# A change to a kernel

A Trainium2 kernel in raw Bass. Each change is traced through the code before it is run; then its result is given, and at the end why.

## The inputs

From the reference program:

~~~python
D_MODEL = 1024
BATCH = 1
SEQ = 256
DEPTH = 4
CHUNK = 64
N_MIXERS = 3
EPS = 1e-6
N_FOX = (DEPTH + 2) // 3
N_S5 = (DEPTH + 1) // 3
N_POOL = DEPTH // 3
FOX_HEADS = 16
FOX_HEAD_DIM = D_MODEL // FOX_HEADS
Q_BLOCK = 128
FOX_IN = 3 * D_MODEL + FOX_HEADS
FORGET_BIAS_CENTER = 3.0
S5_GROUP = 16
S5_GROUPS = D_MODEL // S5_GROUP
S5_STATE = 64
S5_DT_MIN = 1e-3
S5_DT_MAX = 1e-1
POOL_WINDOWS = (2, 4, 8, 16)
POOL_GROUPS = len(POOL_WINDOWS)
POOL_WIDTH = D_MODEL // POOL_GROUPS
D_FF = -(-8 * D_MODEL // (3 * 256)) * 256
F32 = jnp.float32
DEPTH_2 = 2
ROPE_BASE = 10000.0
LN_EPS = 1e-5
NEG = -1e30
RET_HEADS = 4
RET_DIM = 64
RET_W = RET_HEADS * RET_DIM
MLA_HEADS = 8
MLA_NOPE = 64
MLA_ROPE = 32
MLA_V = 64
MLA_Q_RANK = 256
MLA_KV_RANK = 128
MLA_W = MLA_HEADS * MLA_V
MLSTM_HEADS = 4
MLSTM_DIM = 64
MLSTM_W = MLSTM_HEADS * MLSTM_DIM
MLSTM_CONV = 4
MIX_W = RET_W + MLA_W + MLSTM_W
D_IN = sum(IN_SIZES)
D_FF_2 = 2816
N_EXPERTS = 8
TOP_K = 2
D_FF_EXPERT = 3584
def setup_inputs(seed=0):
    out = dict(first_inputs(seed))
    for name, value in second_inputs(seed + 1).items():
        if name != "x":
            out[name + "_2"] = value
    return out
def setup_inputs(seed=0):
    import zlib
    import numpy as np
    out = dict(_drawn_inputs(seed))
    spreads = {}
    factors = {'s5_a_re': 62.792,
     'pool_b': 7.781,
     'ret_gn_w_2': 28.514,
     'mla_q_norm_w_2': 8.0,
     'mla_kv_norm_w_2': 8.0,
     'mlstm_conv_b_2': 8.0,
     'mlstm_b_i_2': 8.0,
     'mlstm_gn_w_2': 8.0,
     'ln1_w_2': 3.332,
     'ln1_b_2': 3.355,
     'ln2_w_2': 3.801,
     'ln2_b_2': 3.406}
    for name, (base, spread) in spreads.items():
        noise = np.random.default_rng([zlib.crc32(name.encode()), seed]).standard_normal(out[name].shape)
        drawn = base * np.exp(spread * noise) if base else spread * noise
        out[name] = jnp.asarray(drawn.astype(out[name].dtype))
    for name, factor in factors.items():
        out[name] = (out[name] * factor).astype(out[name].dtype)
    return out
~~~

## The kernel

This version passes the check below. Parts that the changes do not touch are left out, as marked.

~~~python
from contextlib import ExitStack
import numpy as np
import concourse.bass as bass
from concourse import mybir
P = 128
S = 256
TT = S // P
D = 1024
KD = D // P
DEPTH1 = 4
N_HEADS = 16
HD = 64
D_FF = 2816
# ... lines 14 to 25 left out
NEG = -1e30
RING = 3
PROB_X = 23552
SLOT = 6144
FC = 256
NSUB = FC // P
CAP = 88
EW = 896
ET = EW // P
ET_A = 4
# ... lines 36 to 41 stand in the diff
ALU = mybir.AluOpType
ACT = mybir.ActivationFunctionType
F32 = mybir.dt.float32
BF16 = mybir.dt.bfloat16
# ... lines 46 to 49 left out
def constant_table():
# ... lines 51 to 56 left out
    chunk = np.where(q < (k // 64 + 1) * 64, 0.0, NEG)
    late["mla_mask"] = np.concatenate([chunk, np.zeros((P, P)), chunk], 1)
    up = np.where(q >= k, 0.0, NEG)
# ... lines 60 to 107 left out
    at, out, n = {}, [], 0
    for part in (early, late):
# ... lines 110 to 132 left out
        self.count = {}
# ... lines 134 to 140 left out
    def up(self, name, n=1):
        self.count[name] = self.count.get(name, 0) + n
        return self.value(name)
# ... lines 144 to 146 left out
        reg, adds, before, rounds = self.loops.pop()
# ... lines 148 to 159 left out
def build(nc, inp, table, out):
# ... lines 161 to 163 left out
    with ctx:
        def sb(name, shape, dt=F32):
            return ctx.enter_context(nc.sbuf_tensor(name, shape, dt))
        def sem(name):
            return ctx.enter_context(nc.semaphore(name))
        ring = sb("ring", [P, RING, SLOT])
# ... lines 170 to 177 left out
        arena = sb("arena", [P, ARENA])
# ... lines 179 to 184 left out
        ps = ctx.enter_context(nc.psum_tensor("ps", [P, 8, 512], F32))
# ... lines 186 to 217 left out
        v_rows = cv(TT, D)
# ... lines 219 to 221 left out
        cv = Carve()
        cv(TT, D)
        silu = cv(2, NSUB * S)
        hid = cv(2, NSUB * S)
# ... lines 226 to 237 stand in the diff
        v_g = cv(8, GPT, CK, C5)
        k_all = cv(8, CK, C5)
        uT = cv(8, S)
        b_zip = cv(C5 + G5 * 2 * C5)
        cv.at = 25616
        s5p = cv(12, G5)
        a_re, a_im, dt5, mag, phi_hi, phi_lo, k_re, k_im, t0, t1, t2, t3 = (s5p[:, i, :] for i in range(12))
# ... lines 245 to 273 left out
        rowv = arena[:, 15360:17408].rearrange("p (a n) -> p a n", a=2)
# ... lines 275 to 321 left out
        loaded = [sem(f"slot_loaded{i}") for i in range(RING)]
        released = [sem(f"slot_released{i}") for i in range(RING)]
# ... lines 324 to 328 left out
        x_part = sem("x_quarters_ready")
        z_ready = sem("normalised_rows_ready")
        norm_loaded = sem("norm_vectors_loaded")
        gate_scaled = sem("gate_scaled")
        t_ready = sem("weight_sums_ready")
# ... lines 334 to 340 stand in the diff
        full_dve = sem("psum_full_for_dve")
        drained_act = sem("act_drained_psum")
        drained_dve = sem("dve_drained_psum")
        act_to_dve = sem("act_result_for_dve")
        dve_to_act = sem("dve_result_for_act")
        dve_to_pe = sem("dve_result_for_pe")
        act_step = sem("act_step_done")
        dve_step = sem("dve_step_done")
        gate_full = sem("gate_full")
        up_full = sem("up_full")
        silu_ready = sem("silu_ready")
        hid_ready = sem("hidden_ready")
# ... lines 353 to 369 left out
        rows_loaded = sem("row_vectors_loaded")
# ... lines 371 to 378 left out
        MAGIC = 1.5 * 2.0 ** 23
        PI = 3.1415925
        TWO_PI_HI, TWO_PI_LO = 6.28125, 2 * np.pi - 6.28125
        block = ctx.enter_context(nc.Block())
# ... lines 383 to 390 stand in the diff
            use = [0]
            sp.dma_start(x[:, :, :], inp["x"][0].rearrange("(t p) d -> p t d", p=P)).then_inc(x_loaded, 16)
            sp.dma_start(const[:, :], table[:, 0:n_early]).then_inc(const_loaded, 16)
            def slot_free():
                slot = use[0] % RING
                use[0] += 1
                if use[0] > RING:
                    sp.wait_ge(released[slot], t.up(f"released{slot}"))
                return slot
            def piece(w, c0, n, kt=KD):
                slot = slot_free()
                dst = ring[:, slot, 0:kt * n].rearrange("p (k n) -> p k n", n=n)
                src = w.rearrange("(k p) n -> p k n", p=P)[:, :, c0:c0 + n]
                cuts = [0, (kt + 2) // 3, (2 * kt + 2) // 3, kt] if kt > 2 else None
                if cuts:
                    for a, b in zip(cuts, cuts[1:]):
                        sp.dma_start(dst[:, a:b], src[:, a:b]).then_inc(loaded[slot], 16)
                else:
                    third = n // 4
                    for a, b in ((0, third), (third, 2 * third), (2 * third, n)):
                        sp.dma_start(dst[:, :, a:b], src[:, :, a:b]).then_inc(loaded[slot], 16)
            def chunk(gate, up, down, f0):
                slot = slot_free()
                for i, w in enumerate((gate, up)):
                    sp.dma_start(ring[:, slot, i * 2048:(i + 1) * 2048].rearrange("p (k n) -> p k n", n=FC),
                                 w.rearrange("(k p) n -> p k n", p=P)[:, :, bass.ds(f0, FC)]).then_inc(loaded[slot], 16)
                sp.dma_start(ring[:, slot, 4096:6144].rearrange("p (s n) -> p s n", n=D),
                             down[bass.ds(f0, FC), :].rearrange("(s p) n -> p s n", p=P)).then_inc(loaded[slot], 16)
            def ffn(key):
# ... lines 420 to 425 stand in the diff
                piece(w, 2048, 512)
                for c0 in (0, D, 512, D + 512):
                    piece(w, c0, 512)
                for c0 in (0, 512):
                    piece(inp["fox_w_out"][j], c0, 512)
            def s5():
                piece(inp["s5_w_in"][0], 0, 512)
                piece(inp["s5_w_in"][0], 512, 512)
                sp.wait_ge(taps_done, 1)
                for c0 in (0, D, 512, D + 512):
                    piece(inp["s5_w_glu"][0], c0, 512)
            def pool():
                piece(inp["pool_w"][0].rearrange("g c d -> (g c) d"), 0, S)
# ... lines 439 to 449 stand in the diff
                    piece(w, c0, n)
                piece(inp["mla_w_uq_2"][l], 0, 768, kt=2)
                piece(inp["mla_w_ukv_2"][l], 0, D, kt=1)
# ... lines 453 to 459 stand in the diff
                    for slot in PIECE_SLOTS[j]:
                        sp.wait_ge(released[slot], t.count[f"released{slot}"] + 1)
                else:
                    sp.wait_ge(z_ready, 4 * TT)
            def expert_stretch(gate, up, down, f0, first):
                def place(j):
                    if first:
                        place_free(j)
                    else:
                        sp.wait_ge(ex_released[j], t.up(f"ex_released{j}"))
                for j, (w, kh) in enumerate(((gate, 0), (up, 0), (gate, 1), (up, 1))):
# ... lines 471 to 479 left out
                sp.dma_start(pieces[5][:, 0:2 * D].rearrange("p (s n) -> p s n", n=D),
                             down[bass.ds(f0 + ET_A * P, 2 * P), :].rearrange("(p s) n -> p s n", s=2)).then_inc(ex_loaded[5], 16)
                sp.dma_start(pieces[5][:, 2 * D:3 * D], down[bass.ds(f0 + (ET - 1) * P, P), :]).then_inc(ex_loaded[5], 16)
            def moe_pass(b):
                for e in range(N_EXP):
                    gate, up, down = (inp[k][0, e] for k in ("moe_w_gate_2", "moe_w_up_2", "moe_w_down_2"))
                    done = 0
                    if b == e == 0:
                        expert_stretch(gate, up, down, 0, True)
                        done = 1
# ... lines 490 to 494 left out
            sp.wait_ge(overflow_ready, 1)
# ... lines 496 to 499 left out
            sp.wait_ge(out_ready, 1)
            sp.dma_start(out[0, 0:P, :], x[:, 0, :]).then_inc(out_stored, 16)
            sp.wait_ge(out_stored, 32)
        @block.scalar
        def _(act):
# ... lines 505 to 525 left out
            def then(ins):
                ins.then_inc(act_step, 1)
                act.wait_ge(act_step, t.up("act_step"))
# ... lines 529 to 548 left out
            def ffn(beside=None, fast=True):
                for c in range(N_CH):
                    par = t.count.get("gate_full", 0) % 2
                    t.up("gate_full")
                    act.wait_ge(gate_scaled, t.up("gate_scaled"))
                    g = gu[:, par, 0, :] if fast else silu[:, par, :]
                    act.activation(g, g, ACT.Silu).then_inc(silu_ready, 1)
                    if beside:
                        beside(c)
# ... lines 558 to 688 left out
            def turned_z(base, w, b, l):
                for j in (0, 2):
# ... lines 691 to 695 left out
                    last = drain(ins)
                return last
            def hybrid(l):
# ... lines 699 to 766 left out
                for c in range(4):
                    name, dst = ("ret_gn_w_2", c) if c < 2 else ("mlstm_gn_w_2", 4 + c)
# ... lines 769 to 866 left out
        def _(pe):
            t = Tally()
            use = [0]
            holder = {}
            def take():
                slot = use[0] % RING
                use[0] += 1
                pe.wait_ge(loaded[slot], t.up(f"loaded{slot}", 48))
                return slot
            def claim(*banks):
                for b in banks:
                    if b in holder:
                        pe.wait_ge(*holder.pop(b))
            def to_act(ins, *banks):
                ins.then_inc(full_act, 1)
                tk = (drained_act, t.up("drained_act"))
# ... lines 883 to 885 left out
            def to_dve(ins, *banks):
                ins.then_inc(full_dve, 1)
                tk = (drained_dve, t.up("drained_dve"))
                for b in banks:
                    holder[b] = tk
                return tk
            done_with = []
            def release(slot):
                done_with.append(slot)
            def carry(ins):
                if done_with:
                    ins.then_inc(released[done_with.pop()], 1)
                return ins
            def to_x(ins, part, bank):
                ins.then_inc(full_dve, 1)
                holder[bank] = (x_part, 4 * t.count["ver"] - 7 + part)
# ... lines 902 to 912 left out
            def rows(o, lhs, i, w, c0, n, kt=KD, k0=0, waits=()):
                for k in range(kt):
                    for first, tk in waits:
                        if k == first:
                            pe.wait_ge(*tk)
# ... lines 918 to 938 left out
            def xT_ready(tks):
                for tk in tks[2:]:
                    pe.wait_ge(*tk)
# ... lines 942 to 954 left out
            def scale_cols(b):
                pe.wait_ge(dve_to_pe, t.up("dve_to_pe"))
                claim(b)
                return to_dve(pe.matmul(ps[:, b, 0:S], lhsT=cst("ones"), rhs=r_diag[:, :, :].rearrange("p i n -> p (i n)"),
                                        start=True, stop=True), b)
            def turn_z(base):
                tks = []
                for i in range(TT):
                    pe.wait_ge(z_ready, t.up("z_ready"))
                    for j in range(4):
                        claim(base + j)
                        for kk in range(2):
                            k = 2 * j + kk
                            ins = pe.transpose(ps[:, base + j, (kk * TT + i) * P:(kk * TT + i + 1) * P],
                                               x[:, i, k * P:(k + 1) * P], ident)
                            if k == i == 0:
                                carry(ins)
# ... lines 972 to 978 stand in the diff
                h_par = h_of(t.count["hid_ready"] % 2)
                w = ring[:, slot, 4096:6144].rearrange("p (s n) -> p s n", n=D)
                def one(s, i, h):
                    return pe.matmul(ps[:, 4 + 2 * i + h, :], lhsT=h_par[:, s * S + i * P:s * S + (i + 1) * P],
                                     rhs=w[:, s, h * 512:(h + 1) * 512], start=(c == s == 0),
                                     stop=(c == N_CH - 1 and s == NSUB - 1), skip_group_check=True)
                if c < N_CH - 1:
                    for s in range(NSUB):
                        for i in range(TT):
                            for h in range(2):
                                ins = one(s, i, h)
                    ins.then_inc(released[slot], 1)
                    return
                t.up("ver")
                for h in range(2):
# ... lines 994 to 1003 stand in the diff
                slots = []
                for c in range(N_CH + 1):
                    if c < N_CH:
                        if c >= 4:
                            pe.wait_ge(turned_kept, c - 3)
                        par = (t.up("chunk") - 1) % 2
                        slot = take()
                        slots.append(slot)
                        claim(2 * par, 2 * par + 1)
                        for half, full in ((0, gate_full), (1, up_full)):
                            w = ring[:, slot, half * 2048:(half + 1) * 2048].rearrange("p (k n) -> p k n", n=FC)
                            for s in range(NSUB):
                                ins = feats(ps[:, 2 * par + half, s * S:(s + 1) * S], w, s * P, P, xT,
                                            waits=waits if c == half == s == 0 else ())
                            ins.then_inc(full, 1)
                        if c == 0:
                            scale_cols(4)
                    if c >= 1:
                        pe.wait_ge(hid_ready, t.count["hid_ready"] + 1)
# ... lines 1023 to 1081 stand in the diff
                    slot, w = wslot(512)
                    for i in range(TT):
                        b = 2 * c + i
                        claim(b)
                        to_x(rows(ps[:, b, :], mixT, i, w, 0, 512, waits=waits if b == 0 else ()), b, b)
                    release(slot)
            def fox(j):
# ... lines 1089 to 1091 left out
                to_dve(feats(ps[0:16, 7, 0:S], w, 512, 16, xT, waits=[(0, waits[1]), (4, waits[3])]), 7)
# ... lines 1093 to 1124 left out
                pe.wait_ge(dve_to_pe, t.up("dve_to_pe"))
# ... lines 1126 to 1195 left out
            def s5():
                waits = raw_xT((0, 1, 2, 3))
                for c in range(2):
                    slot, w = wslot(512)
                    for m in range(4):
# ... lines 1201 to 1207 left out
                        if m % 2 == 1:
                            tk = to_dve(ins, b)
# ... lines 1210 to 1213 left out
                for j in range(GPT):
# ... lines 1215 to 1222 left out
                    if j % 2:
                        tk = (to_act, to_dve)[j // 2 % 2](ins, j // 2)
# ... lines 1225 to 1293 left out
            def pool():
# ... lines 1295 to 1298 left out
                for j in range(4):
                    claim(j)
                    mix = cst(f"pool{WINDOWS[j]}")
                    for kk in range(2):
                        k = 2 * j + kk
                        o = ps[:, j, kk * S:(kk + 1) * S]
                        ins = pe.matmul(o, lhsT=xn[:, 0, k * P:(k + 1) * P], rhs=mix[:, 0:S], start=True, stop=False,
                                        skip_group_check=True)
# ... lines 1307 to 1325 left out
            def attend(pairs, scores, v_of, ahead=None, behind=None, bank=lambda h: 6 + h % 2, of_pair=None):
                pt = {}
                for i in range(pairs + 3):
# ... lines 1329 to 1344 left out
                    if i >= 3:
# ... lines 1346 to 1356 left out
                        old_tk, tk = (tk if h else None), to_dve(ins, b)
# ... lines 1358 to 1378 left out
            def hybrid(l, waits):
# ... lines 1380 to 1385 left out
                tk = to_act(ins, 4, 5)
# ... lines 1387 to 1532 left out
                slots = [wslot(512) for _ in range(2)]
# ... lines 1534 to 1564 left out
            def moe_pass(nth):
# ... lines 1566 to 1590 left out
                def sweep(j, kh, b0, frees, full):
# ... lines 1592 to 1594 left out
                    for f in range(ET):
                        w_f = w_pairs[:, :, f // 2, f % 2] if f < ET - 1 else w[:, :, f * P:(f + 1) * P]
                        bank, c0 = b0 + f // ET_A, f % ET_A * CAP
# ... lines 1598 to 1605 left out
                def down(j, s0, n, frees):
                    pe.wait_ge(ex_loaded[j], t.up(f"ex_loaded{j}", EX_LOADS[j]))
                    pe.wait_ge(hid_ready, t.up("hid_ready"))
                    w = pieces[j].rearrange("p (s n) -> p s n", n=D)
                    for m in range(KD):
                        o = ps[:, 4 + m // 4, (m % 4) * CAP:(m % 4 + 1) * CAP]
                        for s in range(n):
                            for h in HALVES:
                                ins = pe.matmul(o[h], lhsT=w[:, s, m * P + h.start:m * P + h.stop],
                                                rhs=hid_e[:, (s0 + s) * CAP:(s0 + s + 1) * CAP], start=False, stop=False,
                                                skip_group_check=True)
                                if m == s == h.start == 0:
                                    ins.then_inc(ex_released[frees], 1)
                    return ins
# ... lines 1620 to 1633 left out
                with pe.Fori(0, N_EXP) as e:
# ... lines 1635 to 1640 left out
                    for b in (4, 5):
                        pe.matmul(ps[:, b, :], lhsT=zeros[0:1, 0:P], rhs=zeros[0:1, :], start=True, stop=False,
                                  skip_group_check=True)
# ... lines 1644 to 1688 left out
            pe.matmul(pos, lhsT=cst("before"), rhs=sel.rearrange("p i e -> p (i e)"), start=True, stop=False,
                      skip_group_check=True)
# ... lines 1691 to 1699 left out
        def _(dve):
            t = Tally()
            def then(ins):
                ins.then_inc(dve_step, 1)
                dve.wait_ge(dve_step, t.up("dve_step"))
# ... lines 1705 to 1707 left out
            def signal(which, n=1):
                signal_op().then_inc(which, n)
            def drain(ins):
                ins.then_inc(drained_dve, 1)
                return t.up("drained_dve")
            def full():
                dve.wait_ge(full_dve, t.up("full_dve"))
            def raw_xT(g, banks, sums=True):
                for j, b in enumerate(banks):
# ... lines 1717 to 1721 left out
                    if sums and j == 1:
                        dve.wait_ge(drained_dve, t.value("drained_dve"))
                        token_sums(early=True)
                if sums:
                    dve.wait_ge(drained_dve, t.value("drained_dve"))
                    token_sums(early=False)
            def token_sums(early):
                (a11, a12), (a21, a22) = xA
                tt = dve.tensor_tensor
                if early:
                    tt(S3, a11, a21, ALU.subtract).then_inc(s_ready, 1)
                    t.up("s_ready")
                    return
                for o, a, b, op in ((S1, a21, a22, ALU.add), (S2, S1, a11, ALU.subtract), (S4, a12, S2, ALU.subtract)):
                    tt(o, a, b, op).then_inc(s_ready, 1)
                    dve.wait_ge(s_ready, t.up("s_ready"))
            def weight_sums(c, nth):
                use = FAST_USE[nth] + c
                slot, par = use % RING, (N_CH * (nth + 1) + c) % 2
                dve.wait_ge(loaded[slot], 48 * (use // RING + 1))
                (b11, b12), (b21, b22) = blocks(slot)
                t3, t2, t4 = (t_sum[:, par, i] for i in range(3))
                tt = dve.tensor_tensor
                then(tt(t3, b22, b12, ALU.subtract))
                then(tt(b12, b12, b11, ALU.subtract))
# ... lines 1747 to 1752 stand in the diff
                for i in range(TT):
                    ins = dve.tensor_scalar(r_diag[:, i, :], ident, small[:, 6 + i:7 + i], None, ALU.mult)
                ins.then_inc(dve_to_pe, 1)
            def scale_cols(b):
                full()
                dve.wait_ge(drained_dve, drain(dve.tensor_copy(r_cols[:, :], ps[:, b, 0:S])))
# ... lines 1759 to 1769 left out
            def add_x(o, src, alpha):
                if alpha is None:
                    return dve.tensor_tensor(o, o, src, ALU.add)
                return dve.scalar_tensor_tensor(out=o, in0=o, scalar=alpha, in1=src, op0=ALU.mult, op1=ALU.add)
# ... lines 1774 to 1776 left out
            def add_down(alpha):
                for h in range(2):
                    for i in range(TT):
                        full()
                        ins = add_x(x[:, i, h * 512:(h + 1) * 512], ps[:, 4 + 2 * i + h, :], alpha)
                        if alpha is None:
                            ins.then_inc(x_part, 1)
                        else:
                            normalise(ins, i, h)
            def ffn_plain(beside):
                scale_cols(4)
                for c in range(N_CH):
                    par = t.count.get("up_full", 0) % 2
                    dve.wait_ge(gate_full, t.count.get("up_full", 0) + 1)
                    dve.tensor_tensor(two(silu[:, par, :]), two(ps[:, 2 * par, :]), r_two, ALU.mult).then_inc(gate_scaled, 1)
                    dve.wait_ge(up_full, t.up("up_full"))
                    then(dve.tensor_tensor(two(hid[:, par, :]), two(ps[:, 2 * par + 1, :]), r_two, ALU.mult))
                    dve.wait_ge(silu_ready, t.up("silu_ready"))
                    dve.tensor_tensor(hid[:, par, :], silu[:, par, :], hid[:, par, :], ALU.mult).then_inc(hid_ready, 1)
# ... lines 1796 to 1802 stand in the diff
                u2, u3, u4 = (u_sum[:, i] for i in range(3))
# ... lines 1804 to 1809 stand in the diff
                        weight_sums(1, nth)
                    dve.wait_ge(gate_full, t.count.get("up_full", 0) + 1)
                    then(dve.tensor_copy(u2, prod(bA, 0)))
                    tt(out(0, 0), u2, prod(bD, 0), ALU.add)
                    then(tt(u2, u2, prod(bA, 1), ALU.add))
                    dve.wait_ge(mid_full, t.up("mid_full"))
                    tt(u3, u2, prod(bB, 0), ALU.add)
                    then(tt(u4, u2, prod(bB, 1), ALU.add))
                    tt(out(1, 1), u3, prod(bB, 1), ALU.add)
                    dve.wait_ge(up_full, t.up("up_full"))
# ... lines 1820 to 1839 stand in the diff
                        full()
                        ins = add_x(x[:, i, c * 512:(c + 1) * 512], ps[:, banks[2 * c + i], :], alpha)
                        if alpha is None:
                            ins.then_inc(x_part, 1)
                        else:
                            normalise(ins, i, c)
            def fox(j):
# ... lines 1847 to 1852 left out
                dve.wait_ge(drained_dve, drain(ins))
# ... lines 1854 to 1869 left out
                dve.tensor_copy(negC[HD:HD + 16, :], negC[0:16, :]).then_inc(dve_to_pe, 1)
# ... lines 1871 to 2021 left out
            def s5():
# ... lines 2023 to 2096 left out
                for c in range(2):
                    for i in range(TT):
                        full()
                        dve.wait_ge(act_to_dve, t.up("act_to_dve"))
                        b = 4 * c + i
                        tt = dve.tensor_tensor
                        dve.wait_ge(drained_dve, drain(tt(glu[:, 2 * c + i, :], glu[:, 2 * c + i, :], ps[:, b, :], ALU.mult)))
                        xs = x[:, i, c * 512:(c + 1) * 512]
# ... lines 2105 to 2120 stand in the diff
                    dve.wait_ge(act_to_dve, t.up("act_to_dve"))
                    then(dve.reciprocal(small[:, 6 + i:7 + i], small[:, 4 + i:5 + i]))
                    dve.tensor_scalar(xn[:, i, :], x[:, i, :], small[:, 6 + i:7 + i], None, ALU.mult).then_inc(dve_to_pe, 1)
                for i in range(TT):
                    ins = dve.tensor_tensor(x[:, i, :], x[:, i, :], rowv[:, 0, :], ALU.add)
# ... lines 2126 to 2132 left out
                dve.wait_ge(drained_dve, t.value("drained_dve"))
                weight_sums(0, 1)
                mix_out(banks=(4, 5, 6, 7))
            dve.memset(zeros[:, :], 0.0).then_inc(hid_ready, 1)
# ... lines 2137 to 2143 left out
            dve.wait_ge(drained_dve, drain(dve.tensor_copy(vec[:, 0:VEC_TOTAL], ps[:, 7, 0:VEC_TOTAL])))
# ... lines 2145 to 2160 left out
            def normalise(ins, i, h):
                dve.wait_ge(drained_dve, drain(ins))
                then(dve.bn_stats(small[:, 36 + 12 * i + 6 * h:42 + 12 * i + 6 * h], x[:, i, h * 512:(h + 1) * 512]))
                if h:
                    dve.bn_aggr(small[:, 60 + 2 * i:62 + 2 * i], small[:, 36 + 12 * i:48 + 12 * i]).then_inc(dve_to_act, 1)
                    dve.wait_ge(act_to_dve, t.up("act_to_dve"))
                    then(dve.reciprocal(small[:, 6 + i:7 + i], small[:, 4 + i:5 + i]))
                    dve.tensor_scalar(x[:, i, :], x[:, i, :], small[:, 60 + 2 * i:61 + 2 * i], small[:, 6 + i:7 + i],
                                      ALU.subtract, ALU.mult).then_inc(z_ready, 1)
# ... lines 2170 to 2193 left out
                def then(ins):
                    ins.then_inc(late_step, 1)
                    dve.wait_ge(late_step, t.up("late_step"))
# ... lines 2197 to 2415 left out
            lg, mx, ixf, oh1, oh2, sel, gate, posm, wgt, dif = (route[:, i] for i in range(10))
# ... lines 2417 to 2455 left out
~~~

## The check

Each version is built for the chip and then run in the instruction-level simulator with its race detector on. The run must end, and the outputs must be finite and agree with the reference within bounds. A version can fail by a data race, a semaphore race, a deadlock, NaN or inf, wrong values, a read of memory that it has not written, or a refusal by the build. The simulator fills memory that was never written with NaN and refuses most reads of bytes that still belong to an earlier tile. The race detector takes semaphore waits and drains, with what follows from them, as order. Queue order serves between TensorE's matmuls and transposes, except in the row-tile case below; on another engine it does not order a compute instruction's write after an earlier compute instruction's read, whatever the distance. It also counts as data races, when nothing orders them, two engines on one PSUM bank and 32-partition quadrant, reads included; two matmuls from different row tiles of one tiling mode into one bank and quadrant; and two Pool instructions in which different Q7 cores both read or both write the same 16 partitions, the cores being counted from each operand's start partition. A wait on an engine's compute instruction covers its earlier compute instructions. Most reads of SBUF or PSUM bytes last written under another tensor's name are refused, padding included.

## Change 1, to the kernel above

~~~diff
--- before.py
+++ after.py
@@ -36,6 +36,11 @@
 ET_B = ET - ET_A
 NCK, CK = 32, 8
 ARENA = 26384
+N_CH = D_FF // FC
+DOWN_LOADS = [range(1)] + [range(a, a + 2) for a in range(1, N_CH, 2)]
+FFN_USE = N_CH + len(DOWN_LOADS)
+HID_SLOT = FFN_USE - 3
+POOL_USE = 8 + N_CH + 6 + FFN_USE
 LATE_AT = 17408
 HALVES = (slice(0, 64), slice(64, 128))
 PASSES = -(-S // CAP)
@@ -226,12 +231,25 @@
         gu = arena[:, cv.at - 4 * NSUB * S:cv.at].rearrange("p (a u n) -> p a u n", a=2, u=2)
         t_sum = cv(2, 3 * 2 * 4 * P).rearrange("p a (t u k n) -> p a t u k n", t=3, u=2, k=4)
         u_sum = cv(3, 2 * P).rearrange("p a (u n) -> p a u n", u=2)
+        t_flat = t_sum.rearrange("p a t u k n -> p a t (u k n)")
+        def h_sum(i, c, n=1):
+            g, k = c // 4, min(4, N_CH - c // 4 * 4)
+            at = 11008 + 12 * P * g + (k * i + c % 4) * P
+            return arena[:, at:at + n * P].rearrange("p (c n) -> p c n", n=P)
         s_sum = arena[:, 13312:15360].rearrange("p (a k n) -> p a k n", a=4, k=4)
         S1, S2, S3, S4 = (s_sum[:, i] for i in range(4))
         xA = [[xT[:, 4 * h:4 * h + 4, i * P:(i + 1) * P] for h in range(2)] for i in range(TT)]
         def blocks(slot):
             w = ring[:, slot, 0:4096].rearrange("p (u k n) -> p u k n", u=2, n=FC)
             return [[w[:, :, 4 * h:4 * h + 4, f * P:(f + 1) * P] for f in range(2)] for h in range(2)]
+        def kept(use0, c, n=1):
+            at = 4096 + c % 4 * NSUB * S
+            return ring[:, (use0 + HID_SLOT + c // 4) % RING, at:at + n * NSUB * S]
+        def down_blocks(slot, n):
+            w = ring[:, slot, 0:n * NSUB * D].rearrange("p (q s n) -> p q s n", q=n, s=NSUB)
+            return [[w[:, :, s, h * 512:(h + 1) * 512] for h in range(2)] for s in range(2)]
+        def down_sums_at(par, n):
+            return (t_flat[:, par, i, 0:512 * n].rearrange("p (q n) -> p q n", n=512) for i in range(3))
         cv = Carve()
         cv(2 * TT * D)
         wT = cv(8, GPT, P)
@@ -334,7 +352,13 @@
         s_ready = sem("token_sums_ready")
         mid_full = sem("middle_products_full")
         prods_read = sem("products_read")
-        FAST_USE = [25, 37, 56, 76]
+        FAST_USE = [8 + N_CH + 6]
+        for between in (1, 8, 9):
+            FAST_USE.append(FAST_USE[-1] + FFN_USE + between)
+        down_full = sem("down_products_full")
+        down_read = sem("down_products_read")
+        sums_used = sem("down_weight_sums_used")
+        h_ready = sem("hidden_sums_ready")
         def x_at(ver):
             return (x_part, 4 * (ver - 1)) if 2 <= ver <= 9 else (x_ready, 1 if ver == 1 else ver - 8)
         full_act = sem("psum_full_for_act")
@@ -383,8 +407,6 @@
         gu1 = inp["ffn_w_gate_up"]
         FFNS = {("a", i): (gu1[i, :, 0:D_FF], gu1[i, :, D_FF:2 * D_FF], inp["ffn_w_down"][i]) for i in range(DEPTH1)}
         FFNS["b"] = (inp["ffn_w_gate_2"][0], inp["ffn_w_up_2"][0], inp["ffn_w_down_2"][0])
-        N_CH = D_FF // FC
-        POOL_USE = 8 + N_CH + 6 + N_CH
         @block.sync
         def _(sp):
             t = Tally()
@@ -420,6 +442,21 @@
                 gate, up, down = FFNS[key]
                 for c in range(N_CH):
                     chunk(gate, up, down, c * FC)
+            def ffn_two(key):
+                gate, up, down = FFNS[key]
+                for c in range(N_CH):
+                    slot = slot_free()
+                    dst = ring[:, slot, 0:4096].rearrange("p (u k n) -> p u k n", u=2, n=FC)
+                    g, u = (w.rearrange("(k p) n -> p k n", p=P)[:, :, c * FC:(c + 1) * FC] for w in (gate, up))
+                    sp.dma_start(dst[:, 0], g).then_inc(loaded[slot], 16)
+                    for k in (0, 4):
+                        sp.dma_start(dst[:, 1, k:k + 4], u[:, k:k + 4]).then_inc(loaded[slot], 16)
+                for cs in DOWN_LOADS:
+                    slot, n = slot_free(), NSUB * len(cs)
+                    dst = ring[:, slot, 0:n * D].rearrange("p (s n) -> p s n", n=D)
+                    w = down[cs[0] * FC:(cs[0] + len(cs)) * FC, :].rearrange("(s p) n -> p s n", p=P)
+                    for a, b, lo, hi in ((0, n // 2, 0, D), (n // 2, n, 0, 512), (n // 2, n, 512, D)):
+                        sp.dma_start(dst[:, a:b, lo:hi], w[:, a:b, lo:hi]).then_inc(loaded[slot], 16)
             def fox(j):
                 w = inp["fox_w_in"][j]
                 piece(w, 2560, 528)
@@ -439,11 +476,11 @@
             fox(0)
             ffn(("a", 0))
             s5()
-            ffn(("a", 1))
+            ffn_two(("a", 1))
             pool()
-            ffn(("a", 2))
+            ffn_two(("a", 2))
             fox(1)
-            ffn(("a", 3))
+            ffn_two(("a", 3))
             def hybrid(l):
                 w = inp["w_in_2"][l]
                 for c0, n in ((0, 512), (512, 512), (1440, 512), (1952, 520), (1024, 416)):
@@ -453,7 +490,7 @@
                 for c0 in (0, 512):
                     piece(inp["w_out_2"][l], c0, 512)
             hybrid(0)
-            ffn("b")
+            ffn_two("b")
             hybrid(1)
             def place_free(j):
                 if j < N_PIECES - 1:
@@ -972,7 +1009,7 @@
                         if i == TT - 1:
                             tks.append((2 * j, (to_act if j % 2 == 0 else to_dve)(ins, base + j)))
                 return tks
-            def down(c, slot, h_of, plain=True):
+            def down(c, slot, h_of):
                 if c == 0:
                     claim(4, 5, 6, 7)
                 pe.wait_ge(hid_ready, t.up("hid_ready"))
@@ -994,10 +1031,7 @@
                     for i in range(TT):
                         for s in range(NSUB):
                             ins = one(s, i, h)
-                        if plain:
-                            to_x(ins, 2 * h + i, 4 + 2 * i + h)
-                        else:
-                            to_dve(ins, 4 + 2 * i + h)
+                        to_x(ins, 2 * h + i, 4 + 2 * i + h)
                 release(slot)
             def ffn_plain(tks, beside):
                 waits = [(0, tks[1]), (4, tks[3])]
@@ -1023,59 +1057,97 @@
                         beside(c)
                         down(c - 1, slots[c - 1], lambda par: hid[:, par, :])
             def ffn(w11, w12, w22, banks=(0, 2, 1, 3), plain=True):
-                bA, bB, bD, bC = banks
                 turn0 = t.count.get("s_ready", 0)
                 t.up("s_ready", 4)
-                slots = []
-                for c in range(N_CH + 1):
-                    if c < N_CH:
-                        par = (t.up("chunk") - 1) % 2
-                        n = t.up("fast") - 1
-                        slot = take()
-                        slots.append(slot)
-                        if c == 0:
-                            for tk in w11:
-                                pe.wait_ge(*tk)
-                        else:
-                            pe.wait_ge(prods_read, n)
-                        (b11, b12), (b21, b22) = blocks(slot)
-                        t3, t2, t4 = (t_sum[:, par, i] for i in range(3))
-                        (a11, a12), (a21, a22) = xA
-                        def product(bank, at, x_of, w_of):
-                            if c == 0 and at == 0:
-                                claim(bank)
-                            for u in range(2):
-                                o = ps[:, bank, at + u * P:at + (u + 1) * P]
-                                for k in range(4):
-                                    for h in HALVES:
-                                        ins = pe.matmul(o[h], lhsT=w_of[:, u, k, h], rhs=x_of[:, k, :], start=(k == 0),
-                                                        stop=(k == 3))
-                                        carry(ins)
-                            return ins
-                        product(bA, 0, a11, b11)
-                        for tk in w12 if c == 0 else ():
+                use0 = use[0]
+                fast0 = t.count.get("fast", 0)
+                sums0 = t.count.get("t_ready", 0)
+                hid0 = t.count["hid_ready"]
+                (a11, a12), (a21, a22) = xA
+                for c in range(N_CH):
+                    par = (t.up("chunk") - 1) % 2
+                    t.up("fast")
+                    slot = take()
+                    bA, bB, bD, bC = banks if c % 2 == 0 else (4, 5, 6, 7)
+                    if c == 0:
+                        for tk in w11:
                             pe.wait_ge(*tk)
-                        product(bD, 0, a12, b21)
-                        pe.wait_ge(t_ready, n + 1)
-                        if c == 0:
-                            pe.wait_ge(s_ready, turn0 + 1)
-                        product(bB, 0, S3, t3)
-                        for tk in w22 if c == 0 else ():
-                            pe.wait_ge(*tk)
-                        product(bC, 0, a22, t4)
-                        if c == 0:
-                            pe.wait_ge(s_ready, turn0 + 3)
-                        product(bA, 2 * P, S2, t2).then_inc(gate_full, 1)
-                        product(bB, 2 * P, S1, b12).then_inc(mid_full, 1)
-                        if c == 0:
-                            pe.wait_ge(s_ready, turn0 + 4)
-                        product(bC, 2 * P, S4, b22).then_inc(up_full, 1)
-                        if c == 0 and plain:
-                            scale_cols(4)
-                    if c >= 1:
-                        down(c - 1, slots[c - 1], lambda par: gu[:, par, 0, :], plain)
-                for b in banks:
-                    holder[b] = (prods_read, t.count["fast"])
+                    elif c >= 2:
+                        pe.wait_ge(prods_read, fast0 + c - 1)
+                    (b11, b12), (b21, b22) = blocks(slot)
+                    t3, t2, t4 = (t_sum[:, par, i] for i in range(3))
+                    def product(bank, at, x_of, w_of):
+                        if c < 2 and at == 0:
+                            claim(bank)
+                        for u in range(2):
+                            o = ps[:, bank, at + u * P:at + (u + 1) * P]
+                            for k in range(4):
+                                for h in HALVES:
+                                    ins = pe.matmul(o[h], lhsT=w_of[:, u, k, h], rhs=x_of[:, k, :], start=(k == 0),
+                                                    stop=(k == 3))
+                                    carry(ins)
+                        return ins
+                    product(bA, 0, a11, b11)
+                    for tk in w12 if c == 0 else ():
+                        pe.wait_ge(*tk)
+                    product(bD, 0, a12, b21)
+                    pe.wait_ge(t_ready, sums0 + c + 1)
+                    if c == 0:
+                        pe.wait_ge(s_ready, turn0 + 1)
+                    product(bB, 0, S3, t3)
+                    for tk in w22 if c == 0 else ():
+                        pe.wait_ge(*tk)
+                    product(bC, 0, a22, t4)
+                    if c == 0:
+                        pe.wait_ge(s_ready, turn0 + 3)
+                    product(bA, 2 * P, S2, t2).then_inc(gate_full, 1)
+                    product(bB, 2 * P, S1, b12).then_inc(mid_full, 1)
+                    if c == 0:
+                        pe.wait_ge(s_ready, turn0 + 4)
+                    product(bC, 2 * P, S4, b22).then_inc(up_full, 1)
+                    release(slot)
+                    if c == 0 and plain:
+                        scale_cols(7)
+                order = ((3, 5), (4, 4), (5, 6), (1, 0), (2, 1), (6, 2), (7, 3))
+                drained0 = t.count["drained_dve"]
+                last_order = ((1, 0), (2, 1), (6, 2), (7, 3), (4, 4), (3, 5), (5, 6))
+                for n, cs in enumerate(DOWN_LOADS):
+                    last = n == len(DOWN_LOADS) - 1
+                    slot = take()
+                    (b11, b12), (b21, b22) = down_blocks(slot, len(cs))
+                    t3, t2, t4 = down_sums_at((t.count["chunk"] + n) % 2, len(cs))
+                    pe.wait_ge(hid_ready, hid0 + cs[-1] + 1)
+                    pe.wait_ge(h_ready, t.count.get("h_ready", 0) + cs[-1] // 4 + 1)
+                    pe.wait_ge(t_ready, sums0 + N_CH + n + 1)
+                    if n == 0:
+                        pe.wait_ge(prods_read, fast0 + N_CH - 1)
+                    for which, bank in last_order if last else order:
+                        if n == 0 and bank == 0:
+                            pe.wait_ge(prods_read, fast0 + N_CH)
+                        for q, c in enumerate(cs):
+                            h = kept(use0, c).rearrange("p (f i n) -> p f i n", f=2, i=2)
+                            lhs, rhs = {1: (h[:, 0, 0], b11), 2: (h[:, 1, 0], b21), 3: (h_sum(2, c)[:, 0], b22),
+                                        4: (h[:, 1, 1], t4), 5: (h_sum(0, c)[:, 0], b12), 6: (h_sum(1, c)[:, 0], t2),
+                                        7: (h[:, 0, 1], t3)}[which]
+                            ins = carry(pe.matmul(ps[:, bank, :], lhsT=lhs, rhs=rhs[:, q, :], start=(n == 0),
+                                                  stop=(last and q == len(cs) - 1), skip_group_check=True))
+                        if last:
+                            ins.then_inc(down_full, 1)
+                            if which in (2, 4, 5):
+                                part = {2: 0, 4: 1, 5: 3}[which]
+                                holder[bank] = (x_part, 4 * t.count["ver"] - 3 + part) if plain else (drained_dve, drained0 + part + 1)
+                            else:
+                                holder[bank] = (down_read, t.up("down_read"))
+                    release(slot)
+                    if not last:
+                        ins.then_inc(sums_used, 1)
+                t.up("h_ready", 3)
+                t.up("t_ready", FFN_USE)
+                t.up("hid_ready", N_CH)
+                t.up("ver")
+                if not plain:
+                    t.up("drained_dve", 4)
+                holder[7] = (prods_read, t.count["fast"])
             def mix_out(waits):
                 t.up("ver")
                 for c in range(2):
@@ -1747,6 +1819,30 @@
                 then(tt(t2, b22, b12, ALU.subtract))
                 ins = tt(t4, b21, t2, ALU.subtract)
                 ins.then_inc(t_ready, 1)
+            def down_sums(n, nth):
+                use, cs = FAST_USE[nth] + N_CH + n, DOWN_LOADS[n]
+                slot = use % RING
+                dve.wait_ge(loaded[slot], 48 * (use // RING + 1))
+                if n >= 2:
+                    dve.wait_ge(sums_used, t.count.get("sums_used", 0) + n - 1)
+                (b11, b12), (b21, b22) = down_blocks(slot, len(cs))
+                t3, t2, t4 = down_sums_at((N_CH * (nth + 1) + 9 + n) % 2, len(cs))
+                tt = dve.tensor_tensor
+                then(tt(t3, b22, b12, ALU.subtract))
+                then(tt(b12, b12, b11, ALU.subtract))
+                then(tt(t2, b22, b12, ALU.subtract))
+                tt(t4, b21, t2, ALU.subtract).then_inc(t_ready, 1)
+            def hidden_sums(g, nth):
+                n = min(4, N_CH - 4 * g)
+                dve.wait_ge(hid_ready, 1 + N_CH * (nth + 1) + 4 * g + n)
+                h = kept(FAST_USE[nth], 4 * g, n).rearrange("p (c f i n) -> p c f i n", c=n, f=2, i=2)
+                h11, h12, h21, h22 = h[:, :, 0, 0], h[:, :, 1, 0], h[:, :, 0, 1], h[:, :, 1, 1]
+                s1, s2, s4 = (h_sum(i, 4 * g, n) for i in range(3))
+                tt = dve.tensor_tensor
+                then(tt(s1, h21, h22, ALU.add))
+                tt(h21, h11, h21, ALU.subtract)
+                then(tt(s2, s1, h11, ALU.subtract))
+                tt(s4, h12, s2, ALU.subtract).then_inc(h_ready, 1)
             def scale_diag():
                 dve.wait_ge(act_to_dve, t.up("act_to_dve"))
                 then(dve.reciprocal(small[:, 6:8], small[:, 4:6]))
@@ -1796,7 +1892,6 @@
                     beside(c)
                 add_down(None)
             def ffn(nth, alpha=None, beside=None, banks=(0, 2, 1, 3)):
-                bA, bB, bD, bC = banks
                 tt = dve.tensor_tensor
                 def prod(bank, n):
                     return ps[:, bank, 2 * P * n:2 * P * (n + 1)].rearrange("p (u n) -> p u n", u=2)
@@ -1804,6 +1899,7 @@
                 for c in range(N_CH):
                     par = t.count.get("up_full", 0) % 2
                     g, u = gu[:, par, 0, :], gu[:, par, 1, :]
+                    bA, bB, bD, bC = banks if c % 2 == 0 else (4, 5, 6, 7)
                     def out(f, i):
                         return gu[:, par, :, f * S + i * P:f * S + (i + 1) * P]
                     if c == 0:
@@ -1820,20 +1916,62 @@
                     tt(out(1, 0), u4, prod(bC, 1), ALU.add)
                     tt(out(0, 1), u3, prod(bC, 0), ALU.add).then_inc(prods_read, 1)
                     dve.wait_ge(prods_read, t.up("prods_read"))
-                    if 0 < c < N_CH - 1:
-                        weight_sums(c + 1, nth)
+                    if c == 0 and alpha is None:
+                        scale_cols(7)
+                    if c + 2 < N_CH:
+                        weight_sums(c + 2, nth)
+                    else:
+                        down_sums(c + 2 - N_CH, nth)
                     if alpha is None:
-                        if c == 0:
-                            scale_cols(4)
                         tt(two(g), two(g), r_two, ALU.mult).then_inc(gate_scaled, 1)
                         then(tt(two(u), two(u), r_two, ALU.mult))
                     else:
                         signal(gate_scaled, 1)
                     dve.wait_ge(silu_ready, t.up("silu_ready"))
-                    tt(g, g, u, ALU.mult).then_inc(hid_ready, 1)
-                    if beside:
-                        beside(c)
-                add_down(alpha)
+                    tt(kept(FAST_USE[nth], c), g, u, ALU.mult).then_inc(hid_ready, 1)
+                    if c == 5:
+                        hidden_sums(0, nth)
+                for g in (1, 2):
+                    hidden_sums(g, nth)
+                for n in range(2, len(DOWN_LOADS)):
+                    down_sums(n, nth)
+                t.up("sums_used", len(DOWN_LOADS) - 1)
+                if beside:
+                    beside()
+                add_products(alpha)
+            def add_products(alpha):
+                tt = dve.tensor_tensor
+                v2, v3 = (gu[:, 0, i, :] for i in range(2))
+                quarter = [[x[:, i, h * 512:(h + 1) * 512] for h in range(2)] for i in range(TT)]
+                def product_full():
+                    dve.wait_ge(down_full, t.up("down_full"))
+                def done(ins, i, h):
+                    if alpha is None:
+                        ins.then_inc(x_part, 1)
+                    else:
+                        normalise(ins, i, h)
+                def read(ins):
+                    ins.then_inc(down_read, 1)
+                    dve.wait_ge(down_read, t.up("down_read"))
+                product_full()
+                read(dve.tensor_copy(v2, ps[:, 0, :]))
+                then(add_x(quarter[0][0], v2, alpha))
+                product_full()
+                done(tt(quarter[0][0], quarter[0][0], ps[:, 1, :], ALU.add), 0, 0)
+                product_full()
+                read(tt(v2, v2, ps[:, 2, :], ALU.add))
+                then(add_x(quarter[0][1], v2, alpha))
+                product_full()
+                read(tt(v3, v2, ps[:, 3, :], ALU.add))
+                then(add_x(quarter[1][0], v3, alpha))
+                then(add_x(quarter[1][1], v3, alpha))
+                product_full()
+                done(tt(quarter[1][0], quarter[1][0], ps[:, 4, :], ALU.add), 1, 0)
+                product_full()
+                read(tt(quarter[0][1], quarter[0][1], ps[:, 5, :], ALU.add))
+                product_full()
+                done(tt(quarter[0][1], quarter[0][1], ps[:, 6, :], ALU.add), 0, 1)
+                done(tt(quarter[1][1], quarter[1][1], ps[:, 6, :], ALU.add), 1, 1)
             def mix_out(alpha=None, banks=(0, 1, 2, 3)):
                 for c in range(2):
                     for i in range(TT):
@@ -2105,16 +2243,15 @@
                         tt(xs, xs, glu[:, 2 * c + i, :], ALU.add).then_inc(x_part, 1)
                     if c == 0:
                         weight_sums(0, 0)
-            def pool_weights(c):
-                if c == N_CH - 1:
-                    dve.wait_ge(rows_loaded, t.up("rows_loaded", 32))
-                    slot, uses = POOL_USE % RING, POOL_USE // RING + 1
-                    dve.wait_ge(loaded[slot], 48 * uses)
-                    w = ring[:, slot, 0:2048].rearrange("p (g k n) -> p g k n", g=4, k=2)
-                    by_group = rowv[:, 1, :].rearrange("p (g n) -> p g n", g=4).unsqueeze(2).to_broadcast([P, 4, 2, S])
-                    then(dve.tensor_tensor(w, w, by_group, ALU.mult))
-                    then(dve.tensor_tensor(rowv[:, 0, :], rowv[:, 0, :], rowv[:, 1, :], ALU.mult))
-                    signal(dve_to_pe, 1)
+            def pool_weights():
+                dve.wait_ge(rows_loaded, t.up("rows_loaded", 32))
+                slot, uses = POOL_USE % RING, POOL_USE // RING + 1
+                dve.wait_ge(loaded[slot], 48 * uses)
+                w = ring[:, slot, 0:2048].rearrange("p (g k n) -> p g k n", g=4, k=2)
+                by_group = rowv[:, 1, :].rearrange("p (g n) -> p g n", g=4).unsqueeze(2).to_broadcast([P, 4, 2, S])
+                then(dve.tensor_tensor(w, w, by_group, ALU.mult))
+                then(dve.tensor_tensor(rowv[:, 0, :], rowv[:, 0, :], rowv[:, 1, :], ALU.mult))
+                signal(dve_to_pe, 1)
             def pool():
                 dve.wait_ge(late_loaded, 16)
                 for i in range(TT):
~~~

### Trace

1. The diff, in order.
- New constants: N_CH = 11; DOWN_LOADS = [0], [1,2], [3,4], [5,6], [7,8], [9,10]; FFN_USE = 17; HID_SLOT = 14; POOL_USE = 42.
- Views: `h_sum` in the arena, `kept` at ring columns 4096:6144, `down_blocks`, and `down_sums_at` over `t_sum`.
- FAST_USE = 25, 43, 68, 94; four new semaphores.
- SP: `ffn_two` makes 11 gate/up loads and 6 down loads.
- PE: products alternate between two sets of four banks, then a seven-product down stage uses banks 0 to 6.
- DVE: `down_sums`, `hidden_sums`, weight sums two chunks ahead, `add_products`, and `pool_weights` moved to the end.

2. Ring numbering. Fox takes 8 uses, the plain FFN 11, s5 6, so FAST_USE[0] = 25. Each fast FFN takes 17, followed by 1 (pool), 8 (fox) and 9 (hybrid). This gives 43, 68 and 94. POOL_USE = 25 + 17 = 42. PE calls `take()` 11 + 6 times, matching SP. Every `ffn_two` load issues three DMAs, so 48 per use holds. The Trainium skill's DMA page says only the full multiple of 16 means landed; both consumers wait for 48 per use.

3. Can a DMA overwrite `kept`? Gate/up and down loads fill at most columns 0:4096; `kept` starts at 4096. For use0 = 43, group 0 lies in slot (43+14)%3 = 0. Fox(1)'s first piece is use 60, slot 0, and 8·528 = 4224 columns reach into chunk 0. SP waits for the release of use 57, down load 3. Group 0's last reader is load 2 (chunks 3,4). The release rides on load 4's first matmul, after it. Groups 1 and 2 end with loads 4 and 5, which own their slots. The hybrid's 520-wide piece comes later still. Closed by HID_SLOT = FFN_USE − 3.

4. Arena bytes. `gu` is 2048:4096, `t_sum` 4096:10240, `u_sum` 10240:11008. `h_sum` group 0 is 11008:12544, group 1 12544:14080, group 2 (k = 3) 14080:15232. `s_sum` is 13312:15360, so groups 1 and 2 overlap operands of the gate products. Can they be written while PE reads S1 to S4? `hidden_sums(0)` at c = 5 stays below 12544. Groups 1 and 2 follow c = 10's `dve.wait_ge(up_full, ...)`, whose increment is on PE's last product. That wait covers the S reads. `rowv` at 15360 is clear.

5. Product banks. Even chunks use 0 to 3, odd 4 to 7. At c = 2 PE waits for prods_read fast0+1, at c = 10 for fast0+9: each is the chunk two back. Claims run for c < 2. `scale_cols(7)` follows chunk 0 and sets holder[7]; chunk 1 claims 7 before writing bC. DVE performs `scale_cols(7)` after chunk 0's reads, without depending on chunk 1. The down stage waits for fast0+10 (chunk 9) before banks 5, 4, 6, and fast0+11 before bank 0. No two engines share a bank.

6. `t_sum` parity. Chunk c+2's sums overwrite chunk c's after up_full c. Load 0 has PE parity (22+0)%2 at nth = 0 and DVE parity (11+9+0)%2, both 0. Load 2 overwrites load 0 after sums_used +1; load 5 waits for +4. PE makes five increments and DVE adds five. The t_ready order is ws0 to ws10, then ds0 to ds5: 17, as PE expects. A load of one chunk uses 512 columns, two use 1024, which fits `t_flat`.

7. Does the look-ahead deadlock? At c, `weight_sums(c+2)` needs the release of use c−1, carried by chunk c's first matmul, already complete. `down_sums(2)` needs use0+10 released, on load 0's first matmul; load 0 needs h_ready 1, t_ready 12 of this FFN and prods_read of chunk 9, all earlier. `down_sums(3)` needs load 1 to start and finish: sums 1 exist. `down_sums(4)` needs load 2: sums 2 exist and chunk 4 needs h_ready 2, issued before. `down_sums(5)` needs load 3 likewise. `pool_weights` needs use 42, hence the release of 39 on load 4, whose sums precede it. No cycle.

8. Hidden counts. The memset gives 1, the plain FFN 11, so hid0 = 12. `hidden_sums(0,0)` waits for 1+11+4 = 16, the value after chunk 3. Load 5 waits for hid0+11 and h_ready base+3. PE adds 3, 17 and 11 afterwards.

9. Algebra. S1 = h21+h22, S3 = h11−h21 in place, S2 = S1−h11, S4 = h12−S2. T3 = b22−b12, b12 becomes b12−b11, T2 = b22−b12, t4 = b21−T2. PE's table multiplies A11·b11, A12·b21, S4·b22, A22·t4, S1·T1, S2·T2, S3·T3. `add_products` forms C11 = M1+M2, C12 = M1+M6+M5+M3, C21 = M1+M6+M7+M4 and C22 = M1+M6+M7+M5. All four are right. In-place h21 follows a `then` on its earlier reader, and the next `then` covers its write.

10. PSUM accumulation. `start=(n == 0)` is true once per bank, because load 0 holds one chunk. The Trainium skill's PSUM page says such a matmul clears the bank's bits and overwrites; here it covers all 512 columns and 128 partitions. No other start enters banks 0 to 6 before load 5.

11. Handover. Last order is 1,2,6,7,4,3,5 in banks 0,1,2,3,4,5,6; DVE waits for down_full in that order. down_read is incremented for banks 0,2,3,5, matching PE's four tallies. Quarters finish as (0,0),(1,0),(0,1),(1,1): parts 0,1,2,3, the old order. The x_part holder 4·ver−3+part, before `t.up("ver")`, equals the old 4·ver−7+part after it. Non-plain, `normalise` drains four times, matching drained0+part+1 and the tally of 4. Bank 6 is read twice and held to part 3.

12. Own-engine reuse on DVE. gu[par] is read by the `kept` product at c and rewritten at c+2; chunk c+1's `then` waits cover it. v2 and v3 are written after the waits of `hidden_sums` and `down_sums`. x01's second add follows `read`, x11's follows `then`. Operands are SBUF or one PSUM input per DVE instruction, all float32.

13. Callers of `ffn` and ACT's `beside` bodies are left out; nothing printed conflicts. The riskiest access is fox(1)'s 528-wide load over `kept`, closed by the release of use 57. The forecast is a pass.

Verdict before the run: it passes the check (chance of passing: 84 in 100).

### Result

The version passed the check. It also gave the right result on a Trainium2 chip.

## Why change 1 passed

A near version failed with a data race:

~~~text
RaceCondition: Single-core race (core 0)
WRITE(arena) without proper synchronization with prior op READ(arena) which is PE instruction #2766, but this WRITE is only synchronized with PE instructions through #2759.
Prior Instruction I-6453 :  PE Matmult out=[dt.float32@ps_set+1536:[[4096, 128], [1, 512]]] in=[dt.float32@arena_set+7168:[[26384, 128], [1, 512]], dt.float32@ring_set+4224:[[18432, 128], [1, 128]]] start_tensor_calc=True stop_tensor_calc=False tile_size=(128, 128) tile_position=(0, 0)  update:S[down_weight_sums_used]++1
[cut]
~~~

From that version to this one:

~~~diff
--- before.py
+++ after.py
@@ -1116,5 +1116,5 @@
                     slot = take()
                     (b11, b12), (b21, b22) = down_blocks(slot, len(cs))
-                    t3, t2, t4 = down_sums_at((t.count["chunk"] + N_CH + n) % 2, len(cs))
+                    t3, t2, t4 = down_sums_at((t.count["chunk"] + n) % 2, len(cs))
                     pe.wait_ge(hid_ready, hid0 + cs[-1] + 1)
                     pe.wait_ge(h_ready, t.count.get("h_ready", 0) + cs[-1] // 4 + 1)
~~~

The easiest place to break is the two-half buffer `t_sum`, whose half is chosen separately on the two engines. DVE writes down-weight sums into half `(N_CH * (nth + 1) + 9 + n) % 2`. PE reads half `(t.count["chunk"] + n) % 2`. For `nth` 0 these are (20+n)%2 and (22+n)%2, so they agree; each later FFN adds 11 to both.

The near version added `N_CH`, which is odd, so PE read the other half. Its message fits: arena 7168 is 4096 + 3072, the start of half 1 and its `t3`. Output offset 1536 is bank 3, ring 4224 is `h[:, 0, 1]` of chunk 0, and start is true with an increment of `sums_used`. That is load 0's product 7, which should read half 0.

`down_sums(1)` writes half 1 and waits on no `sums_used`, since only `n >= 2` does. It is therefore ordered only after chunk 10's products. It is likely the unnamed WRITE. In the passing version load 0 reads half 0, and the next writer of that half, `down_sums(2)`, waits for `sums_used` +1. The deciding rule, that unordered accesses to the same memory fail when one of them is a write, comes from the check and the message.

The trace in hindsight. The forecast was right. Step 6 decides it: it computes both parities as 0 for load 0, and ties load 2's overwrite to `sums_used` +1. It does not spell out that `down_sums(1)` overwrites chunk 10's half with only `up_full` behind it, which is why the parity matters. Step 13 names the 528-wide load as riskiest, while the near run shows that the parity of step 6 was a live risk. Step 13 also notes that callers of `ffn` and ACT's bodies are left out; the pass settles those doubts for the simulator, and the separate chip result reports a right output there.

To carry over. When a change extends a two-half buffer to a new producer and consumer, compute the half on both engines for the first load, and check which write each reuse wait actually covers.
